# Reordering the seven Strassen-Winograd products of both feed-forward matmuls, with one fewer accumulator

A Trainium2 kernel in Tile, reviewed for correctness before it was run.

## The reference

~~~python
import math
import jax
import jax.numpy as jnp
from jax import lax
import numpy as np
D_MODEL = 1024
BATCH = 1
SEQ = 2048
DEPTH = 1
DEC_BATCH = 8
DEC_SEQ = 8
PAST_LEN = 16384
PAGE_SIZE = 128
MIX_WIDTH = D_MODEL
HGRN_WIDTH = MIX_WIDTH // 2
CONV_WIDTH = MIX_WIDTH - HGRN_WIDTH
HGRN_HEAD_DIM = 128
HGRN_HEADS = HGRN_WIDTH // HGRN_HEAD_DIM
CONV_K = 3
D_FF = 4 * D_MODEL
CHUNK = 64
PROJ_WIDTH = 4 * HGRN_WIDTH + 3 * CONV_WIDTH
SPLITS = (HGRN_WIDTH, 2 * HGRN_WIDTH, 3 * HGRN_WIDTH, 4 * HGRN_WIDTH,
          4 * HGRN_WIDTH + CONV_WIDTH, 4 * HGRN_WIDTH + 2 * CONV_WIDTH)
ALPHA = float((2 * DEPTH) ** 0.25)
BETA = float((8 * DEPTH) ** -0.25)
LN_EPS = 1e-5
RMS_EPS = 1e-6
kernel_name = "hgrn2_shortconv_hybrid_step"
def _layer_norm(x, g, b):
    xf = x.astype(jnp.float32)
    mu = jnp.mean(xf, axis=-1, keepdims=True)
    xc = xf - mu
    var = jnp.mean(xc * xc, axis=-1, keepdims=True)
    y = xc * lax.rsqrt(var + LN_EPS) * g.astype(jnp.float32) + b.astype(jnp.float32)
    return y.astype(x.dtype)
def _hgrn2(q, log_f, k, v, s0):
    bsz, t_len, n_h, d_k = q.shape
    d_v = v.shape[-1]
    c = math.gcd(t_len, CHUNK)
    n = t_len // c
    def to_chunks(a):
        return jnp.moveaxis(a.reshape(bsz, n, c, *a.shape[2:]), 1, 0)
    causal = jnp.tril(jnp.ones((c, c), dtype=bool))[None, :, :, None, None]
    def step(s_prev, inp):
        qc, lfc, kc, vc = inp
        b = jnp.cumsum(lfc, axis=1)
        o_inter = jnp.einsum('bthk,bhkv->bthv', qc * jnp.exp(b), s_prev)
        diff = b[:, :, None] - b[:, None, :]
        decay = jnp.exp(jnp.where(causal, diff, -jnp.inf))
        scores = jnp.einsum('bthk,btshk,bshk->bhts', qc, decay, kc)
        o_intra = jnp.einsum('bhts,bshv->bthv', scores, vc)
        b_last = b[:, -1]
        k_dec = kc * jnp.exp(b_last[:, None] - b)
        s_new = jnp.exp(b_last)[..., None] * s_prev + jnp.einsum('bshk,bshv->bhkv', k_dec, vc)
        return s_new, o_inter + o_intra
    s_fin, o = lax.scan(step, s0, (to_chunks(q), to_chunks(log_f), to_chunks(k), to_chunks(v)))
    o = jnp.moveaxis(o, 0, 1).reshape(bsz, t_len, n_h, d_v)
    return o, s_fin
def _layer(x, s_hgrn, conv_buf, lb, w_in, conv_w, onorm_g, w_out,
           ln1_g, ln1_b, w_ff1, w_ff2, ln2_g, ln2_b):
    bsz, t_len, _ = x.shape
    f32 = jnp.float32
    proj = jnp.einsum('btd,dp->btp', x, w_in)
    q, f_pre, i_val, g, gate_b, gate_c, h = jnp.split(proj, SPLITS, axis=-1)
    shp = (bsz, t_len, HGRN_HEADS, HGRN_HEAD_DIM)
    qh = jax.nn.silu(q.astype(f32)).reshape(shp)
    lbh = lb.reshape(HGRN_HEADS, HGRN_HEAD_DIM)
    log_f = jnp.logaddexp(jnp.log(lbh), jnp.log1p(-lbh) + jax.nn.log_sigmoid(f_pre.astype(f32).reshape(shp)))
    kh = -jnp.expm1(log_f)
    vh = i_val.astype(f32).reshape(shp)
    o, s_new = _hgrn2(qh, log_f, kh, vh, s_hgrn.astype(f32))
    o = o * lax.rsqrt(jnp.mean(o * o, axis=-1, keepdims=True) + RMS_EPS)
    o = o.reshape(bsz, t_len, HGRN_WIDTH) * onorm_g.astype(f32) * jax.nn.silu(g.astype(f32))
    u = gate_c * h
    full = jnp.concatenate([conv_buf.astype(u.dtype), u], axis=1)
    conv_out = sum(conv_w[j] * full[:, j:j + t_len] for j in range(CONV_K))
    yc = gate_b * conv_out
    new_buf = full[:, t_len:]
    mix = jnp.einsum('btm,md->btd', jnp.concatenate([o.astype(x.dtype), yc], axis=-1), w_out)
    x = _layer_norm(ALPHA * x + mix, ln1_g, ln1_b)
    hid = jnp.square(jax.nn.relu(jnp.einsum('btd,df->btf', x, w_ff1)))
    x = _layer_norm(ALPHA * x + jnp.einsum('btf,fd->btd', hid, w_ff2), ln2_g, ln2_b)
    return x, s_new, new_buf
def setup_inputs(seed: int = 0) -> dict:
    key = jax.random.key(seed)
    ks = jax.random.split(key, 16)
    nrm = jax.random.normal
    x_prompt = nrm(ks[0], (BATCH, SEQ, D_MODEL), jnp.float32)
    x_sample = nrm(ks[1], (DEC_BATCH, DEC_SEQ, D_MODEL), jnp.float32)
    state_hgrn = 0.5 * nrm(ks[2], (DEPTH, DEC_BATCH, HGRN_HEADS, HGRN_HEAD_DIM, HGRN_HEAD_DIM), jnp.float32)
    state_conv = 0.5 * nrm(ks[3], (DEPTH, DEC_BATCH, CONV_K - 1, CONV_WIDTH), jnp.float32)
    col_scale = jnp.concatenate([
        jnp.ones((2 * HGRN_WIDTH,), jnp.float32), jnp.full((HGRN_WIDTH,), BETA, jnp.float32),
        jnp.ones((HGRN_WIDTH + 2 * CONV_WIDTH,), jnp.float32), jnp.full((CONV_WIDTH,), BETA, jnp.float32)])
    w_in = nrm(ks[4], (DEPTH, D_MODEL, PROJ_WIDTH), jnp.float32) * (D_MODEL ** -0.5) * col_scale
    lb_logits = nrm(ks[5], (DEPTH, HGRN_WIDTH), jnp.float32)
    conv_w = nrm(ks[6], (DEPTH, CONV_K, CONV_WIDTH), jnp.float32) * (CONV_K ** -0.5)
    onorm_g = 1.0 + 0.01 * nrm(ks[7], (DEPTH, HGRN_WIDTH), jnp.float32)
    w_out = nrm(ks[8], (DEPTH, MIX_WIDTH, D_MODEL), jnp.float32) * (MIX_WIDTH ** -0.5) * BETA
    ln1_g = 1.0 + 0.01 * nrm(ks[9], (DEPTH, D_MODEL), jnp.float32)
    ln1_b = 0.01 * nrm(ks[10], (DEPTH, D_MODEL), jnp.float32)
    w_ff1 = nrm(ks[11], (DEPTH, D_MODEL, D_FF), jnp.float32) * (D_MODEL ** -0.5) * BETA
    w_ff2 = nrm(ks[12], (DEPTH, D_FF, D_MODEL), jnp.float32) * (D_FF ** -0.5) * BETA
    ln2_g = 1.0 + 0.01 * nrm(ks[13], (DEPTH, D_MODEL), jnp.float32)
    ln2_b = 0.01 * nrm(ks[14], (DEPTH, D_MODEL), jnp.float32)
    return {"x_prompt": x_prompt, "x_sample": x_sample,
            "state_hgrn": state_hgrn, "state_conv": state_conv,
            "w_in": w_in, "lb_logits": lb_logits, "conv_w": conv_w, "onorm_g": onorm_g,
            "w_out": w_out, "ln1_g": ln1_g, "ln1_b": ln1_b,
            "w_ff1": w_ff1, "w_ff2": w_ff2, "ln2_g": ln2_g, "ln2_b": ln2_b}
def reference(x_prompt, x_sample, state_hgrn, state_conv, w_in, lb_logits, conv_w, onorm_g,
              w_out, ln1_g, ln1_b, w_ff1, w_ff2, ln2_g, ln2_b):
    p = jax.nn.softmax(lb_logits.astype(jnp.float32), axis=0)
    cum = jnp.cumsum(p, axis=0)
    lower_bounds = cum - cum[0:1]
    yp, ys = x_prompt, x_sample
    hp_list, cp_list, hs_list, cs_list = [], [], [], []
    for l in range(DEPTH):
        weights = (w_in[l], conv_w[l], onorm_g[l], w_out[l], ln1_g[l], ln1_b[l],
                   w_ff1[l], w_ff2[l], ln2_g[l], ln2_b[l])
        s0 = jnp.zeros((BATCH, HGRN_HEADS, HGRN_HEAD_DIM, HGRN_HEAD_DIM), jnp.float32)
        b0 = jnp.zeros((BATCH, CONV_K - 1, CONV_WIDTH), x_prompt.dtype)
        yp, hp, cp = _layer(yp, s0, b0, lower_bounds[l], *weights)
        ys, hs, cs = _layer(ys, state_hgrn[l], state_conv[l], lower_bounds[l], *weights)
        hp_list.append(hp.astype(x_prompt.dtype))
        cp_list.append(cp.astype(x_prompt.dtype))
        hs_list.append(hs.astype(state_hgrn.dtype))
        cs_list.append(cs.astype(state_conv.dtype))
    new_hgrn_prompt = jnp.stack(hp_list, axis=0)
    new_conv_prompt = jnp.stack(cp_list, axis=0)
    new_hgrn_sample = jnp.stack(hs_list, axis=0)
    new_conv_sample = jnp.stack(cs_list, axis=0)
    return (yp, ys, new_hgrn_prompt, new_conv_prompt, new_hgrn_sample, new_conv_sample)
_first_inputs = setup_inputs
def setup_inputs(seed=0):
    import zlib
    import numpy as np
    out = dict(_first_inputs(seed))
    spreads = {}
    factors = {}
    for name, (base, spread) in spreads.items():
        noise = np.random.default_rng([zlib.crc32(name.encode()), seed]).standard_normal(out[name].shape)
        drawn = base * np.exp(spread * noise) if base else spread * noise
        out[name] = jnp.asarray(drawn.astype(out[name].dtype))
    for name, factor in factors.items():
        out[name] = (out[name] * factor).astype(out[name].dtype)
    return out
_narrow_inputs = setup_inputs
def setup_inputs(seed=0):
    out = dict(_narrow_inputs(seed))
    wider = {'onorm_g': 12.0, 'ln1_g': 6.37, 'ln1_b': 6.49, 'ln2_g': 6.17, 'ln2_b': 6.46}
    for name, times in wider.items():
        mean = out[name].mean()
        out[name] = (mean + times * (out[name] - mean)).astype(out[name].dtype)
    return out
_drawn_inputs = setup_inputs
def setup_inputs(seed=0):
    import zlib
    import numpy as np
    out = dict(_drawn_inputs(seed))
    spreads = {}
    factors = {}
    for name, (base, spread) in spreads.items():
        noise = np.random.default_rng([zlib.crc32(name.encode()), seed]).standard_normal(out[name].shape)
        drawn = base * np.exp(spread * noise) if base else spread * noise
        out[name] = jnp.asarray(drawn.astype(out[name].dtype))
    for name, factor in factors.items():
        out[name] = (out[name] * factor).astype(out[name].dtype)
    return out
~~~

## The kernel before

This version passed the check below.

Parts that the change does not touch are left out, as marked.

~~~python
from contextlib import ExitStack
from itertools import chain
import numpy as np
import concourse.bass as bass
import concourse.tile as tile
from concourse import mybir
from concourse._compat import with_exitstack
F32 = mybir.dt.float32
F32R = mybir.dt.float32r
U8 = mybir.dt.uint8
AF = mybir.ActivationFunctionType
ALU = mybir.AluOpType
AX = mybir.AxisListType
P = 128
D = 1024
KT = D // P
SEQ = 2048
TB = 512
NB = SEQ // TB
NC = TB // P
NS = 64
SB = 1
NH = 4
NF = 32
FC = 4
ALPHA = float(2.0 ** 0.25)
LN_EPS = 1e-5
RMS_EPS = 1e-6
SLOT = TB + NS
NSLOT = 29
NCH = NF // FC
RAW = {"B11": 0, "B21": 1, "B12": 2, "B22": 3}
SUMS = ("T1", "T2", "T3", "T4")
PRODUCTS = (("T4", "D"), ("B11", "A"), ("B21", "C"), ("T2", "A"), ("T1", "B"), ("T3", "A"), ("B22", "B"))
SLOT_OF = {"B21": 3, "B11": 1, "T4": 2, "T2": 2, "T1": 1, "B22": 3, "T3": 0}
INTO = {"C": {"B21": ((2, 0, 1),)}, "D": {"T4": ((0, 0, 1),)},
        "A": {"B11": ((2, 0, 1),), "T2": ((2, 1, -1),), "T3": ((0, 1, -1), (0, 0, 1))},
        "B": {"T1": ((0, 1, -1),), "B22": ((2, 1, -1),)}}
SAMPLE = {"B21": (1, ((0, 1),)), "B11": (0, ((0, 1), (1, -1))), "T1": (0, ((1, 1),)), "B22": (1, ((1, 1),))}
X_PLACES = (("T4", 6), ("B11", 6), ("B21", 6), ("T3", 6), ("B22", 5))
QUARTER = {"B11": (0, 0), "B21": (1, 0), "B12": (0, 1), "B22": (1, 1)}
NPLAIN = 2
NPART = 4
SUMMED = {"T2": ("T4", 2, 0, 2), "T1": ("B11", 1, 2, 1), "B22": ("B21", 3, 2, 3)}
M_ORDER = (4, 5, 6, 7, 0, 1, 2, 3)
@with_exitstack
def hybrid_step(ctx, tc, a, o):
    nc = tc.nc
    v, s, g, te = nc.vector, nc.scalar, nc.gpsimd, nc.tensor
    cst = ctx.enter_context(tc.tile_pool(name="cst", bufs=1))
    pool = ctx.enter_context(tc.tile_pool(name="pool", bufs=1))
    scratch = ctx.enter_context(tc.tile_pool(name="scratch", bufs=1, space=bass.MemoryType.DRAM))
    psum = ctx.enter_context(tc.tile_pool(name="psum", bufs=8, space=bass.MemoryType.PSUM))
    count = [0]
    def new(shape, tag, bufs, dt=F32, of=None):
        count[0] += 1
        return (of or pool).tile(list(shape), dt, tag=tag, bufs=bufs, name=f"{tag}{count[0]}")
    phase = {}
    def enter(name):
        if phase:
            phase["pool"].__exit__(None, None, None)
        phase["in"] = name[0]
        phase["pool"] = tc.tile_pool(name=name, bufs=1, reuse_waits="tile")
        phase["of"] = phase["pool"].__enter__()
    def S(shape=(P, SLOT), dt=F32):
        assert phase["in"] == "m"
        return new(shape, "S", NSLOT, dt, phase["of"])
    def TMP():
        return S((P, 4, P)) if phase["in"] == "m" else new((P, 4, P), "tmp", 2, F32, phase["of"])
    def TOK(dt=F32):
        return new((P, D), "tok", 8, dt)
    def X():
        return [[new((P, 4, SLOT), "X", 4, F32R) for _ in range(2)] for _ in range(2)]
    def SM(shape):
        return new(shape, "sm", 16)
    def SQ(shape):
        return new(shape, "sq", 10, F32, phase["of"])
    def PS(shape=(P, 512)):
        count[0] += 1
        return psum.tile(list(shape), F32, tag="ps", bufs=8, name=f"ps{count[0]}")
    ident = cst.tile([P, P], F32, name="ident")
    masks = cst.tile([P, 7, NC * 64], U8, name="masks")
    ones = cst.tile([P, P], F32R, name="ones")
    smask = cst.tile([NS, 8], F32, name="smask")
    small = cst.tile([P, 36], F32, name="small")
    lnb = cst.tile([P, 2, D], F32, name="lnb")
    nhalf = cst.tile([P, NH], F32, name="nhalf")
    tick = cst.tile([P, 1], F32, name="tick")
    halo = cst.tile([P, 4, 2], F32, name="halo")
    lw = cst.tile([P, 6, NH], F32, name="lw")
    lbl, onorm, convw = small[:, 0:4], small[:, 4:8], small[:, 8:20]
    lngt, lnbt = small[:, 20:28], small[:, 28:36]
    lb, omlb = lw[:, 4, :], lw[:, 5, :]
    enter("m0")
    mask_f = S((P, 7, 64))
    def load_constants():
        nc.sync.dma_start(small, a["small"])
        nc.sync.dma_start(ident, a["ident"])
        nc.sync.dma_start(mask_f, a["masks"])
        nc.sync.dma_start(smask, a["smask"])
        g.memset(nhalf, -0.5)
        g.memset(halo, 0.0)
        g.memset(ones.bitcast(F32), 1.0)
    def constants():
        v.tensor_reduce(lw[:, 0, :], lbl.unsqueeze(2), axis=AX.X, op=ALU.max)
        v.tensor_tensor(lw[:, 1, :], lbl, lw[:, 0, :], ALU.subtract)
        s.activation(lw[:, 2, :], lw[:, 1, :], AF.Exp)
        v.tensor_reduce(lw[:, 3, :], lw[:, 2, :].unsqueeze(2), axis=AX.X, op=ALU.add)
        v.reciprocal(lw[:, 0, :], lw[:, 3, :])
        v.tensor_tensor(lw[:, 1, :], lw[:, 2, :], lw[:, 0, :], ALU.mult)
        v.tensor_tensor(lb, lw[:, 1, :], lw[:, 1, :], ALU.subtract)
        v.tensor_scalar(omlb, lb, -1.0, 1.0, ALU.mult, ALU.add)
        v.tensor_copy(masks.rearrange("p l (c t) -> p l c t", c=NC),
                      mask_f.unsqueeze(2).to_broadcast([P, 7, NC, 64]))
    later = []
    def flush():
        for _ in range(len(later)):
            later.pop(0)()
    def flush_all():
        while later:
            flush()
    def split(hi, lo, src):
        s.activation(hi, src, AF.Copy)
        later.append(lambda: v.tensor_tensor(lo, src, hi.bitcast(F32), ALU.subtract))
    units, handles, stages = [], {}, {}
    at = {"dma": 0, "split": 0}
# ... lines 127 to 139 left out
    def unit_split():
# ... lines 141 to 159 left out
        def low():
            wl = TOK(F32R) if spare else new((P, D), "wl", 4, F32R)
            if scale is None:
                v.tensor_tensor(wl, st, wh.bitcast(F32), ALU.subtract)
            else:
                v.scalar_tensor_tensor(wl, st, scale, wh.bitcast(F32), ALU.mult, ALU.subtract)
            handles[i] = (wh, wl)
        later.append(low)
    def ahead(i):
        flush()
        while at["split"] < min(len(units), i):
            flush()
            if at["dma"] < min(len(units), at["split"] + 3):
# ... lines 173 to 211 left out
    def layer_norm2(z, n, dst):
# ... lines 213 to 215 left out
        def a2():
            v.scalar_tensor_tensor(z[:n], z[:n], st[0][:n, 12:13], lnb[:n, 0, :], ALU.subtract, ALU.mult)
        def a3():
            v.scalar_tensor_tensor(z[:n], z[:n], st[0][:n, 15:16], lnb[:n, 1, :], ALU.mult, ALU.add)
# ... lines 220 to 224 left out
    def x_units(b):
# ... lines 226 to 236 left out
        def use_s(st):
# ... lines 238 to 241 left out
            for i in range(2):
                hi, lo = (x[i][:, :, TB:TB + NS] for x in xt[b])
                split(hi, lo, src[:, 4 * i:4 * i + 4, :])
        return [(a["xt"][b, u], D, lambda st, u=u: use(st, u)) for u in range(4)] + ([(a["xst"], KT * NS, use_s)] if b == SB else [])
    def w_in(i):
        return add_unit(a["w_in"][i])
    sums1 = [{k: scratch.tile([P, 2, D // 2], F32, tag=f"{k}_a{c}", bufs=1, name=f"{k}_a{c}") for k in SUMS}
             for c in range(NCH)]
    sums = [{k: scratch.tile([P, D], F32, tag=f"{k}_b{c}", bufs=1, name=f"{k}_b{c}") for k in SUMS} for c in range(NCH)]
# ... lines 251 to 258 left out
    def make_sums(at, cs):
        for to, of, acc in (("T1", "B11", False), ("T3", "B22", False), ("T1", "B12", True), ("T3", "B12", True),
                            ("T2", "T3", False), ("T2", "B11", True), ("T4", "T2", False), ("T4", "B21", True)):
            for c in cs:
                if acc:
# ... lines 264 to 266 left out
                yield
    def hold(x):
        g.tensor_tensor(tick, x, x, ALU.add)
    making = (None for pair in zip(make_sums(quarter2, range(NPART)), make_sums(quarter1, range(NPART, NCH))) for _ in pair)
    making1 = chain(make_sums(quarter2, range(NPART, NCH)), make_sums(quarter1, range(NPLAIN, NPART)))
    for b in range(NB):
# ... lines 273 to 287 left out
        for part in range(NCH // NPART):
            ff1, ff2 = [], []
            cs = range(part * NPART, (part + 1) * NPART)
            for c in cs:
                if b == 0 and NPLAIN <= c < NPART:
                    ff1 += [(f, c, add_unit(a["w_ff1"][f])) for f in range(c * FC, c * FC + FC)]
                elif c >= NPLAIN:
                    ff1 += [(step, c, add_unit(quarter1(c, step))) for step, _ in PRODUCTS]
            if b == NB - 1:
                cs = [c for c in cs if c < NCH - 1]
            for step, _ in PRODUCTS:
                for c in cs:
                    ff2.append((step, c, add_unit(quarter2(c, step))))
                    if (step, c) in X_PLACES and nx:
                        src, cols, use = nx.pop(0)
                        add_unit(src, cols=cols, use=use)
# ... lines 304 to 312 left out
    for b in range(NB):
        pl = plan[b]
        samp = b == SB
        ncols = TB + (NS if samp else 0)
        segs = [(0, 512)] if not samp else [(0, 256), (256, 320)]
        nt = NC + (1 if samp else 0)
        tsz = [P] * NC + ([NS] if samp else [])
        tcol = [c * P for c in range(nt)]
        if b > 0:
            flush_all()
            enter(f"m{b}")
        if b == 0:
            while at["split"] < 7:
                if at["split"] >= 6:
                    unit_dma()
# ... lines 328 to 332 left out
        tot7 = SM((P, NH, NC))
        tot3 = SM((P, NH, 8)) if samp else None
        sscs, skds = {}, {}
        vg = {}
# ... lines 337 to 348 left out
        def m1():
            for i in range(8):
                h, isf = i // 2, i % 2
                banks = yield from ptile(pl["m1"][i])
                if not isf:
# ... lines 354 to 356 left out
                    def silu(h=h, q=q, sg=sg, banks=banks):
                        for (c0, n), ps in zip(segs, banks):
                            v.tensor_tensor(q[:, c0:c0 + n], ps[:, :n], sg[:, c0:c0 + n], ALU.mult)
                        qs[h] = q
                    later.append(silu)
                else:
                    sp, sn = S(), S()
# ... lines 364 to 369 left out
                    fs[h], ks[h] = sp, sn
                    later.append(lambda h=h: ready.append(h))
                yield
        def m2():
            for part in range(2):
# ... lines 375 to 388 left out
                for t in range(nt):
# ... lines 390 to 393 left out
                    if t == NC:
                        up = upper(banks[t])
                        def gate_s(z=z, up=up, ps=banks[t], part=part):
# ... lines 397 to 402 left out
                            gates.append(True)
                        later.append(gate_s)
                    elif part == 0:
                        s.activation(vg[t][:n, 0:512], banks[t][:n, :], AF.Copy)
                    else:
                        s.activation(vg[t][:n, 512:1024], banks[t][:n, :], AF.Sigmoid)
                        def gate(z=vg[t][:n, 512:1024], ps=banks[t][:n, :]):
                            v.tensor_tensor(z, ps, z, ALU.mult)
                            gates.append(True)
                        later.append(gate)
            xpair.clear()
        ych, ycl = [], []
        ycp = S((P, 4, P), F32R) if samp else None
        def m3():
            for ct in range(4):
# ... lines 418 to 438 left out
                def taps(t=t, u=u, us=us, w0=w0, w1=w1, w2=w2, ct=ct):
                    v.scalar_tensor_tensor(t[:, 0:TB], u[:, 1:1 + TB], w1, t[:, 0:TB], ALU.mult, ALU.add)
                    v.scalar_tensor_tensor(t[:, 0:TB], u[:, 2:2 + TB], w2, t[:, 0:TB], ALU.mult, ALU.add)
                    if samp:
                        ts_ = t[:, TB:TB + NS].rearrange("p (b t) -> p b t", t=8)
                        v.tensor_scalar(ts_, us[:, :, 0:8], w0, None, ALU.mult)
                        v.scalar_tensor_tensor(ts_, us[:, :, 1:9], w1, ts_, ALU.mult, ALU.add)
                        v.scalar_tensor_tensor(ts_, us[:, :, 2:10], w2, ts_, ALU.mult, ALU.add)
                        nc.gpsimd.dma_start(o["cs"][ct], us[:, :, 8:10])
                later.append(taps)
                yield
                banks = yield from ptile(pl["m3"][ct][2])
# ... lines 451 to 453 left out
                split(hi[:, :TB], lo[:, :TB], t[:, :TB])
                if samp:
                    split(ycp[:, ct, 0:NS], ycp[:, ct, NS:P], t[:, TB:ncols])
                ych.append(hi)
# ... lines 458 to 461 left out
        def head(h):
# ... lines 463 to 467 left out
            sch = sc.rearrange("p c t -> p (c t)")
            if samp:
                ssc = SQ((P, NS))
                sscs[h] = ssc
# ... lines 472 to 475 left out
            def sample_scores(lev):
                if not samp or lev > 2:
                    return
                ps = PS()
# ... lines 480 to 483 left out
                L = 1 << lev
# ... lines 485 to 491 left out
            def decay(lev):
                nonlocal cur, off, end
                L = 1 << lev
# ... lines 495 to 506 left out
                cur, off = tt, noff
                if samp and lev == 2:
                    v.tensor_copy(tot3[:, h, :], tt[:, noff + TB // 8:noff + TB // 8 + 8])
            class Sums:
# ... lines 511 to 519 left out
                def low(self):
                    self.lo = S((P, self.n), F32R)
                    v.tensor_tensor(self.lo, self.p, self.hi.bitcast(F32), ALU.subtract)
                def sums(self):
                    ps = PS()
# ... lines 525 to 553 left out
            for lev in range(2, 7):
                ps = PS((P, NC, P))
                L = 1 << lev
# ... lines 557 to 577 left out
            kds[h] = kd
            if samp:
                ps2 = PS()
                te.transpose(ps2[:NS, :P], k[:, TB:TB + NS], ident)
# ... lines 582 to 585 left out
        def out_stages(c, pso, n):
            ms = SM((P, 12))
            og = S((P, NH, P))
            for h in range(NH):
                s.activation(og[:n, h, :], pso[:n, h, :], AF.Square, scale=float(P ** -0.5),
                             accum_out=ms[:n, h:h + 1])
            yield
# ... lines 593 to 610 left out
        def chunks():
            nonlocal carry
            while len(kds) < NH or len(vg) < nt:
                yield
            sts = [carry]
# ... lines 616 to 631 left out
            if b == NB - 1:
                nc.gpsimd.dma_start(o["hp"].rearrange("h k v -> k h v"), carry)
            while len(gates) < nt:
                yield
            live = []
            c = 0
            smp = sample() if samp else None
            while c < NC or live or smp:
                for gen in list(live):
                    if next(gen, 0) == 0:
                        live.remove(gen)
                if c < NC:
# ... lines 644 to 654 left out
                    c += 1
                elif smp:
                    r = next(smp, 0)
                    if r == 0:
                        smp = None
                    elif r is not None:
                        gen = out_stages(NC, r, NS)
                        next(gen)
# ... lines 663 to 702 left out
        def recur():
            live, nxt = [], 0
            while live or nxt < NH:
                if nxt < NH and nxt in ready:
                    live.append(head(nxt))
                    nxt += 1
# ... lines 709 to 726 left out
        for i, _ in enumerate(main()):
            rec_step()
            if b == 0 and i >= 6:
                if i == 6:
                    hold(ks[0][:, 0:1])
                next(making, 0)
                next(making, 0)
            if b == 1 and i % 2 == 0:
                next(making1, 0)
            if i >= 16 and i % (3 if samp else 4) == 0:
                rec_step()
            if i % 2 == 0:
                pump()
        while bg:
            pump()
        norm_weights(0)
# ... lines 743 to 747 left out
        def norm_steps(tl):
# ... lines 749 to 775 left out
            for i, t in enumerate(tl):
                steps[i][0].append(lambda t=t: stats(t))
                steps[i + 1][0].append(lambda t=t: scale(t))
                for k in range(2):
                    steps[at_][1].append(lambda t=t, k=k: flip(t, k))
                    steps[at_ + 1][0].append(lambda t=t, k=k: part(t, k))
                    at_ += 1 if tsz[t] == P else k
            return steps
# ... lines 784 to 795 left out
        def drain():
            while lnq:
                before()
                after()
# ... lines 800 to 813 left out
        def twice(passes, i):
# ... lines 815 to 817 left out
                ahead(us[min(2, len(us) - 1)][1] + 1)
                yield held.pop()
            for j, (x, u) in enumerate(us):
                w = weights(u, 1 if i == 0 and j == len(us) - 1 else 0)
                if i == 0 and j >= len(us) - 2:
                    held.append((x, w))
                yield x, w
        for ps_i, tl in enumerate(pl["tiles"]):
            for t in tl:
                n = tsz[t]
                x1[t] = TOK()
                src = a["x"][b * TB + t * P:b * TB + t * P + n, :] if t < NC else a["xs"]
                nc.sync.dma_start(x1[t][:n, :], src)
            banks = {(t, dh): PS() for t in tl for dh in range(2)}
            for i, (m, (wh, wl)) in enumerate(twice(pl["m4"], ps_i)):
                before()
                if m < 4:
                    while not all(t in cath for t in tl):
                        rec_step()
                    flush()
                for t in tl:
                    cs = slice(tcol[t], tcol[t] + P)
                    for dh in range(2):
                        ds_ = slice(dh * 512, dh * 512 + 512)
                        if t == NC:
                            mm_pair(banks[t, dh], cath[t][:, m, :] if m < 4 else ycp[:, m - 4, :],
                                    wh[:, ds_], wl[:, ds_], i == 0, i == 7)
                        else:
                            lh, ll = ((cath[t][:, m, :], catl[t][:, m, :]) if m < 4
                                      else (ych[m - 4][:, cs], ycl[m - 4][:, cs]))
                            mm3(banks[t, dh], lh, ll, wh[:, ds_], wl[:, ds_], i == 0, i == 7)
                rec_step()
                after()
            for t in tl:
                n = tsz[t]
                for dh in range(2):
                    ds_ = slice(dh * 512, dh * 512 + 512)
                    add_sum(x1[t][:n, ds_], banks[t, dh], t, True)
            drain()
            lnq += norm_steps(tl)
        cath, catl, ych, ycl = {}, {}, [], []
        flush_all()
        enter(f"f{b}")
        raw, hid, written = {}, {}, [0] * NCH
        def F(shape, tag, bufs, dt=F32):
            return new(shape, tag, bufs, dt, phase["of"])
        rs = {}
        def sample_values(c, f):
            part = c // NPART
            if part not in rs:
                rs[part] = TOK().rearrange("p (f t) -> p f t", t=NS)
            return rs[part][:, f % (NPART * FC):f % (NPART * FC) + 2, :]
        def values(c):
            if c not in raw:
                raw[c] = F((P, 4, 2, 256), "raw", NPART)
            return raw[c]
        def chunk_done(c):
            r = raw[c]
            later.append(lambda: v.tensor_tensor(r[:, 0], r[:, 1], r[:, 0], ALU.subtract))
        def ff1(f, w, sg):
            wh, wl = w
            before()
            c, odd, q = f // FC, f % FC // 2, f % 2
            r = values(c)[:, 2 * odd:2 * odd + 2, q, :]
            banks = [PS() for _ in sg]
            for k in range(KT):
                for (c0, n), ps in zip(sg, banks):
                    mm3(ps[:, :n], wh[:, k * P:(k + 1) * P], wl[:, k * P:(k + 1) * P],
                        x1h[k][:, c0:c0 + n], x1l[k][:, c0:c0 + n], k == 0, k == KT - 1)
            for (c0, n), ps in zip(sg, banks):
                m = min(c0 + n, TB) - c0
                z = r[:, c0 // 256:(c0 + m) // 256]
                s.activation(z, ps[:, :m].rearrange("p (s t) -> p s t", t=256), AF.Relu)
                s.activation(z, z, AF.Square)
                if n > m:
                    z = sample_values(c, f - q)[:, q, :]
                    s.activation(z, ps[:, m:n], AF.Relu)
                    s.activation(z, z, AF.Square)
                written[c] += n
            if written[c] == 4 * ncols:
                chunk_done(c)
            after()
        xq = {"B21": [x[1][:, :, 256:] for x in x1g], "B11": [x[0][:, :, 256:] for x in x1g],
              "T4": [x[1][:, :, 0:256] for x in x1g]}
        def sum_steps():
            (h0, h1), (l0, l1) = ([x[:, :, 0:256] for x in y] for y in x1g)
            sa = F((P, 2, 4, 256), "raw", NPART)
            s1, s2 = sa[:, 0], sa[:, 1]
            r1, r2 = xr[0][:, 0], xr[0][:, 1]
            def parts(key, src, wide, half, tiles):
                xq[key] = tiles
                split(*(x[:, :, 0:256] for x in tiles), src)
                if wide and samp:
                    for x, y in zip(tiles, x1g):
                        s.activation(x[:, :, 256:], y[half][:, :, TB:TB + NS].bitcast(F32), AF.Copy)
            def wide():
                return [F((P, 4, 256 + NS), "sw", 4, F32R) for _ in range(2)]
            v.tensor_tensor(s1, h1, h0, ALU.subtract)
            yield
            v.tensor_tensor(s1, s1, l1, ALU.add)
            v.tensor_tensor(s1, s1, l0, ALU.subtract)
            yield
            v.scalar_tensor_tensor(s2, s1, -1.0, r1, ALU.mult, ALU.subtract)
            parts("T2", s2, False, 0, [TOK(F32R).rearrange("p (k t) -> p k t", k=4) for _ in range(2)])
            yield
            parts("T1", s1, True, 0, wide())
            v.tensor_tensor(r1, r1, h0, ALU.subtract)
            yield
            v.tensor_tensor(r1, r1, l0, ALU.subtract)
            parts("T3", r1, False, 0, [F((P, 4, 256), "sn", 2, F32R) for _ in range(2)])
            yield
            v.scalar_tensor_tensor(r2, r2, -1.0, s2, ALU.mult, ALU.subtract)
            parts("B22", r2, True, 1, wide())
            xr.clear()
            yield
        def relu2(z):
            s.activation(z, z, AF.Relu)
            s.activation(z, z, AF.Square)
        fb = {}
        def ff1_product(step, c, w):
            wh, wl = w
            before()
            r = values(c)
            k = to[step]
            if k not in fb:
                if samp and k != "D":
                    fb[k] = [PS()[:, :256 + NS] for _ in range(2)]
                else:
                    ps = PS((P, 2, 256))
                    fb[k] = [ps[:, q, :] for q in range(2)] + [ps]
                first = True
            else:
                first = False
            banks_ = fb[k]
            xh_, xl_ = xq[step]
            n = 256 + NS if samp and step in SAMPLE else 256
            for kk in range(4):
                for q in range(2):
                    cs = slice(q * 512 + kk * P, q * 512 + kk * P + P)
                    mm3_on(banks_[q][:, :n], wh[:, cs], wl[:, cs], xh_[:, kk, :n], xl_[:, kk, :n],
                           first and kk == 0 and (q == 0 or len(banks_) == 2), kk == 3)
            def out(slot, op):
                pairs_ = [(r[:, slot], banks_[2])] if len(banks_) == 3 else [(r[:, slot, q], banks_[q][:, :256]) for q in range(2)]
                for z, ps in pairs_:
                    if op < 2:
                        s.activation(z, ps, AF.Copy, scale=(1.0, -1.0)[op])
                    else:
                        v.tensor_tensor(z, z, ps, (ALU.add, ALU.subtract)[op - 2])
            def sout(half, op):
                if samp:
                    z = sample_values(c, c * FC + 2 * half)
                    for q in range(2):
                        ps = banks_[q][:, 256:]
                        if op < 2:
                            s.activation(z[:, q, :], ps, AF.Copy, scale=(1.0, -1.0)[op])
                        else:
                            v.tensor_tensor(z[:, q, :], z[:, q, :], ps, ALU.add)
                    if op == 2:
                        later.append(lambda: relu2(z))
            if step == "T4":
                out(0, 0)
            elif step == "B11":
                out(1, 0)
                sout(0, 0)
                sout(1, 1)
            elif step == "B21":
                out(1, 2)
                sout(0, 2)
                later.append(lambda: relu2(r[:, 1]))
            elif step == "T2":
                out(3, 1)
            elif step == "T1":
                out(2, 1)
            elif step == "T3":
                out(2, 3)
                out(0, 2)
                later.append(lambda: relu2(r.rearrange("p (a b) q t -> p a b q t", b=2)[:, :, 0]))
            else:
                out(3, 3)
                sout(1, 2)
                later.append(lambda: relu2(r[:, 3]))
                fb.clear()
                if b < NB - 1 or c < NCH - 1:
                    later.append(lambda: chunk_done(c))
            after()
        to = dict(PRODUCTS)
        for f, w in twice(pl["f0"], 0):
            ff1(f, w, [(0, 256)])
        drain()
        flush()
        making_sums = sum_steps()
        for _ in range(6):
            lnq += [([lambda: next(making_sums, 0)], [])]
        for f, w in twice(pl["f0"], 1):
            ff1(f, w, [(256, ncols - 256)])
        drain()
        for t, dh in ((2, 0), (3, 0), (0, 0), (1, 0), (2, 1), (3, 1), (0, 1), (1, 1), (4, 0), (4, 1)):
            if t < nt:
                lnq += [([lambda t=t, dh=dh: affine(t, dh)], [])]
                if b and len(lnq) % 3 == 2:
                    lnq.append(([], []))
        queue = []
        def prepare():
            if not queue:
                return
            step, c = queue.pop(0)
            r = raw[c]
            x = r[:, SLOT_OF[step]]
            h, l = F((P, 2, 256), "h", 3, F32R), F((P, 2, 256), "l", 3, F32R)
            split(h, l, x)
            hid[step, c] = (h, l)
            if step in SUMMED:
                assert (step, c) in summed
            seen.add((step, c))
            if step == PRODUCTS[-1][0]:
                del raw[c]
        summed, seen, sumq = set(), set(), []
        def sum_rows():
            k, c = sumq.pop(0)
            need, to_, of, less = SUMMED[k]
            assert (need, c) in seen
            summed.add((k, c))
            r = raw[c]
            later.append(lambda: v.scalar_tensor_tensor(r[:, to_], r[:, of], -1.0, r[:, less], ALU.mult, ALU.subtract))
        touched = set()
        def add_to(t, dh, bank, sign):
            z = x1[t][:, dh * 512:dh * 512 + 512]
            op = ALU.add if sign > 0 else ALU.subtract
            if (t, dh) in touched:
                v.tensor_tensor(z, z, bank, op)
            else:
                touched.add((t, dh))
                v.scalar_tensor_tensor(z, z, ALPHA, bank, ALU.mult, op)
        slow = []
        def sample_sums(bank, into):
            up = upper(bank)
            v.tensor_tensor(up, up, bank[:NS, :], ALU.add)
            def add(dh, sign):
                z = x1[NC][:NS, dh * 512:dh * 512 + 512]
                op = ALU.add if sign > 0 else ALU.subtract
                if (NC, dh) in touched:
                    v.tensor_tensor(z, z, up, op)
                else:
                    touched.add((NC, dh))
                    v.scalar_tensor_tensor(z, z, ALPHA, up, ALU.mult, op)
            for dh, sign in into:
                slow.append(lambda dh=dh, sign=sign: add(dh, sign))
        for part, (ff1_units, ff2_units) in enumerate(pl["parts"]):
            queue += [(step, c) for step, c, _ in ff2_units]
            for i, (step, c, u) in enumerate(ff1_units):
                if part == 1 and i in (4, 12):
                    norm_weights(1, (i // 8,))
                if len(ff1_units) - 5 <= i < len(ff1_units) - 3:
                    prepare()
                if b == 0 and part == 0:
                    if i == 0:
                        for _ in making:
                            pass
                    ff1(step, weights(u), segs)
                    hold(values(c)[:, 0, 0, 0:1])
                    next(making1, 0)
                    next(making1, 0)
                else:
                    ff1_product(step, c, weights(u))
                    if b == 0 and i < 8:
                        hold(values(c)[:, 0, 0, 0:1])
                        next(making1, 0)
            drain()
            if part == 1:
                xq.clear()
            sumq += [(k, c) for k in SUMMED for c in sorted({c for _, c, _ in ff2_units})]
            nsum = 0
            spairs = []
            squeue = [c * FC + 2 * SAMPLE[step][0] for step, c, _ in ff2_units if samp and step in SAMPLE]
            def sample_rows():
                if squeue:
                    f = squeue.pop(0)
                    hp = F((P, 2, P), "hp", 2, F32R)
                    split(hp[:, :, 0:NS], hp[:, :, NS:P], sample_values(f // FC, f))
                    spairs.append(hp)
            banks = {}
            sample_rows()
            cfirst, clast = ff2_units[0][1], ff2_units[-1][1]
            for n_, (step, c, u) in enumerate(ff2_units):
                w = weights(u)
                for _ in range(2 if len(slow) > 4 else 1):
                    if slow:
                        later.append(slow.pop(0))
                while sumq and (nsum * 3 + 6) // 2 <= n_:
                    sum_rows()
                    nsum += 1
                parts = [tuple(x[:, q * 512:q * 512 + 512] for x in w) for q in range(2)]
                prepare()
                if step in SAMPLE:
                    sample_rows()
                if pl["last"] and step == PRODUCTS[-1][0] and c >= NCH - 3:
                    if c == NCH - 3:
                        last = [F((P, 4, 2, 256), "raw", NPART, F32R) for _ in range(2)]
                    for x in ((0, 2), (1, 3))[c - NCH + 3]:
                        split(last[0][:, x], last[1][:, x], raw[NCH - 1][:, x])
                k = to[step]
                first = k not in banks
                if first:
                    banks[k] = [PS() for _ in range(2)]
                h, l = hid.pop((step, c))
                if b == 0 and n_ % 3 == 0:
                    hold(h[:, 0, 0:1].bitcast(F32))
                    next(making1, 0)
                for p in range(2):
                    cs = slice(p * P, p * P + P)
                    for q, (rh, rl) in enumerate(parts):
                        mm3_on(banks[k][p], h[:, q, cs], l[:, q, cs], rh, rl, first and q == 0, c == clast and q == 1)
                if samp and step in SAMPLE:
                    if c == cfirst:
                        ys = PS()
                    hp = spairs.pop(0)
                    for q, (rh, rl) in enumerate(parts):
                        mm_pair(ys, hp[:, q, :], rh, rl, c == cfirst and q == 0, c == clast and q == 1)
                if c == clast:
                    for t0, dh, sign in INTO[k][step]:
                        for p in range(2):
                            slow.append(lambda z=(t0 + p, dh, banks[k][p], sign): add_to(*z))
                    if samp and step in SAMPLE:
                        sample_sums(ys, SAMPLE[step][1])
            flush_all()
            while slow:
                slow.pop(0)()
        def dst(t):
            return o["y"][b * TB + t * P:b * TB + t * P + tsz[t], :] if t < NC else o["ys"]
        if b == NB - 1:
            c = NCH - 1
            ws = [weights(u) for u in pl["last"]]
            flush_all()
            h, l = last
            sts = [SM((P, 17)) for _ in range(nt)]
            def scaled(t):
                st = sts[t]
                v.scalar_tensor_tensor(st[:, 16:17], st[:, 12:13], -1.0, st[:, 15:16], ALU.mult, ALU.mult)
                s.activation(x1[t], x1[t], AF.Identity, scale=st[:, 15:16], bias=st[:, 16:17])
            def stored(t):
                for dh in range(2):
                    ds_ = slice(dh * 512, dh * 512 + 512)
                    z = x1[t][:, ds_]
                    v.tensor_tensor(z, z, lnb[:, 0, ds_], ALU.mult)
                    g.tensor_tensor(z, z, lnb[:, 1, ds_], ALU.add)
                    nc.sync.dma_start(dst(t)[:, ds_], z)
            for t in range(nt):
# ... lines 1165 to 1181 left out
            s.activation(lo, lo, AF.Identity, scale=st[:, 15:16], bias=st[:, 16:17])
            v.scalar_tensor_tensor(hi, hi, st[:, 12:13], lnb[:, 0, 512:], ALU.subtract, ALU.mult)
            v.scalar_tensor_tensor(hi, hi, st[:, 15:16], lnb[:, 1, 512:], ALU.mult, ALU.add)
            nc.sync.dma_start(dst(t)[:, 512:], hi)
# ... lines 1186 to 1192 left out
def _masks():
    m = np.zeros((P, 7, 64), np.float32)
    for lev in range(5):
        L = 1 << lev
# ... lines 1197 to 1240 left out
_OUTS = {"y": (SEQ, D), "ys": (NS, D), "hp": (NH, P, P), "cp": (P, 4, 2), "hs": (8, NH, P, P), "cs": (4, P, 8, 2)}
def kernel(**inputs):
# ... lines 1243 to 1246 left out
    a = {k: nc.dram_tensor(f"in_{k}", x.shape, mybir.dt.from_np(x.dtype), kind="ExternalInput").ap()
         for k, x in arrays.items()}
    o = {k: nc.dram_tensor(f"out_{k}", sh, F32, kind="ExternalOutput").ap() for k, sh in _OUTS.items()}
# ... lines 1250 to 1263 left out
~~~

## The change

The T4 product moves from first to last and accumulates into bank set A behind B11, T2 and T3, so the separate D accumulator disappears from both feed-forward layers. In the first layer the last quadrant then comes straight out of PSUM through Relu and Square. In the second layer `chunk_done` now forms A22 − A21, and the operand sums of T2 and T3 are derived in place in slot 1. The sum schedule, the places of the next block's x loads and the pacing `hold` follow the new order.

~~~diff
--- before.py
+++ after.py
@@ -30,19 +30,18 @@
 NSLOT = 29
 NCH = NF // FC
 RAW = {"B11": 0, "B21": 1, "B12": 2, "B22": 3}
 SUMS = ("T1", "T2", "T3", "T4")
-PRODUCTS = (("T4", "D"), ("B11", "A"), ("B21", "C"), ("T2", "A"), ("T1", "B"), ("T3", "A"), ("B22", "B"))
-SLOT_OF = {"B21": 3, "B11": 1, "T4": 2, "T2": 2, "T1": 1, "B22": 3, "T3": 0}
-INTO = {"C": {"B21": ((2, 0, 1),)}, "D": {"T4": ((0, 0, 1),)},
-        "A": {"B11": ((2, 0, 1),), "T2": ((2, 1, -1),), "T3": ((0, 1, -1), (0, 0, 1))},
-        "B": {"T1": ((0, 1, -1),), "B22": ((2, 1, -1),)}}
+PRODUCTS = (("B11", "A"), ("B21", "C"), ("T2", "A"), ("T1", "B"), ("T3", "A"), ("B22", "B"), ("T4", "A"))
+SLOT_OF = {"B21": 3, "B11": 1, "T4": 2, "T2": 1, "T1": 0, "B22": 3, "T3": 1}
+INTO = {"C": {"B21": ((2, 0, 1),)}, "B": {"T1": ((0, 1, -1),), "B22": ((2, 1, -1),)},
+        "A": {"B11": ((2, 0, 1),), "T2": ((2, 1, -1),), "T3": ((0, 1, -1),), "T4": ((0, 0, 1),)}}
 SAMPLE = {"B21": (1, ((0, 1),)), "B11": (0, ((0, 1), (1, -1))), "T1": (0, ((1, 1),)), "B22": (1, ((1, 1),))}
-X_PLACES = (("T4", 6), ("B11", 6), ("B21", 6), ("T3", 6), ("B22", 5))
+X_PLACES = (("B11", 6), ("B21", 6), ("T1", 6), ("B22", 6), ("T4", 5))
 QUARTER = {"B11": (0, 0), "B21": (1, 0), "B12": (0, 1), "B22": (1, 1)}
 NPLAIN = 2
 NPART = 4
-SUMMED = {"T2": ("T4", 2, 0, 2), "T1": ("B11", 1, 2, 1), "B22": ("B21", 3, 2, 3)}
+SUMMED = {"T2": ("B11", 1, 0, 1), "B22": ("B21", 3, 1, 3), "T3": ("T2", 1, 1, 2)}
 M_ORDER = (4, 5, 6, 7, 0, 1, 2, 3)
 @with_exitstack
 def hybrid_step(ctx, tc, a, o):
     nc = tc.nc
@@ -872,9 +871,9 @@
                 raw[c] = F((P, 4, 2, 256), "raw", NPART)
             return raw[c]
         def chunk_done(c):
             r = raw[c]
-            later.append(lambda: v.tensor_tensor(r[:, 0], r[:, 1], r[:, 0], ALU.subtract))
+            later.append(lambda: v.tensor_tensor(r[:, 0], r[:, 2], r[:, 0], ALU.subtract))
         def ff1(f, w, sg):
             wh, wl = w
             before()
             c, odd, q = f // FC, f % FC // 2, f % 2
@@ -939,9 +938,9 @@
             before()
             r = values(c)
             k = to[step]
             if k not in fb:
-                if samp and k != "D":
+                if samp:
                     fb[k] = [PS()[:, :256 + NS] for _ in range(2)]
                 else:
                     ps = PS((P, 2, 256))
                     fb[k] = [ps[:, q, :] for q in range(2)] + [ps]
@@ -958,9 +957,11 @@
                            first and kk == 0 and (q == 0 or len(banks_) == 2), kk == 3)
             def out(slot, op):
                 pairs_ = [(r[:, slot], banks_[2])] if len(banks_) == 3 else [(r[:, slot, q], banks_[q][:, :256]) for q in range(2)]
                 for z, ps in pairs_:
-                    if op < 2:
+                    if op == 4:
+                        s.activation(z, ps, AF.Relu)
+                    elif op < 2:
                         s.activation(z, ps, AF.Copy, scale=(1.0, -1.0)[op])
                     else:
                         v.tensor_tensor(z, z, ps, (ALU.add, ALU.subtract)[op - 2])
             def sout(half, op):
@@ -973,11 +974,9 @@
                         else:
                             v.tensor_tensor(z[:, q, :], z[:, q, :], ps, ALU.add)
                     if op == 2:
                         later.append(lambda: relu2(z))
-            if step == "T4":
-                out(0, 0)
-            elif step == "B11":
+            if step == "B11":
                 out(1, 0)
                 sout(0, 0)
                 sout(1, 1)
             elif step == "B21":
@@ -989,14 +988,16 @@
             elif step == "T1":
                 out(2, 1)
             elif step == "T3":
                 out(2, 3)
-                out(0, 2)
-                later.append(lambda: relu2(r.rearrange("p (a b) q t -> p a b q t", b=2)[:, :, 0]))
-            else:
+                later.append(lambda: relu2(r[:, 2]))
+            elif step == "B22":
                 out(3, 3)
                 sout(1, 2)
                 later.append(lambda: relu2(r[:, 3]))
+            else:
+                out(0, 4)
+                s.activation(r[:, 0], r[:, 0], AF.Square)
                 fb.clear()
                 if b < NB - 1 or c < NCH - 1:
                     later.append(lambda: chunk_done(c))
             after()
@@ -1079,9 +1080,9 @@
                     next(making1, 0)
                 else:
                     ff1_product(step, c, weights(u))
                     if b == 0 and i < 8:
-                        hold(values(c)[:, 0, 0, 0:1])
+                        hold(values(c)[:, 1, 0, 0:1])
                         next(making1, 0)
             drain()
             if part == 1:
                 xq.clear()
@@ -1102,9 +1103,9 @@
                 w = weights(u)
                 for _ in range(2 if len(slow) > 4 else 1):
                     if slow:
                         later.append(slow.pop(0))
-                while sumq and (nsum * 3 + 6) // 2 <= n_:
+                while sumq and nsum + 3 <= n_:
                     sum_rows()
                     nsum += 1
                 parts = [tuple(x[:, q * 512:q * 512 + 512] for x in w) for q in range(2)]
                 prepare()
~~~

## The check

The check is the build for the chip, then a run in the instruction-level simulator with its race detector on. The run must end, and the outputs must be finite and agree with the reference within bounds. The ways it can end:

A. it passes
B. a data race: two accesses to the same memory (SBUF, PSUM or DRAM) that nothing orders, a PSUM bank conflict among them
C. a semaphore race: a wait that different increments can meet, or an increment or clear that is not ordered with a wait and can change what the wait sees
D. deadlock or hang: instructions wait on each other for ever, whether the build finds the cycle, the simulator stops, or the run times out
E. NaN or inf turns up in an output or on the way
F. wrong values: finite, but they differ from the reference by more than the check allows
G. a read of memory that was never written or still holds another tile's data, or an access out of bounds
H. the build refuses the kernel: no space, an operand or instruction that the hardware rules do not allow, or a check of the builder such as low-precision accumulation
I. the chip stops the program with an error

## The review, before the run

**Algebra, first layer.** With s1 = A22−A21, S2 = −s1−A11 and S3 = A11−A21, bank A holds P1, then U2 = P1+P6, then U3 = U2+P7. The old code made slot 0 as T4 + U3, which is now A after T4. `out(0, 4)` applies Relu to exactly that, and Square follows. Slot 2 = −P5−U3 is complete at T3 and slot 3 at B22. Safe.

**Algebra, second layer.** `r[:, 2] - r[:, 0]` gives s1 in slot 0, which T1 reads.
- T2 `(1, 0, 1)`: r1 = −s1−A11 = S2.
- B22 `(3, 1, 3)`: r3 = −S2−A12, the same operand as before.
- T3 `(1, 1, 2)`: r1 = −S2−A22 = A11−A21 = S3.
- T4 reads slot 2, which nothing overwrites.

INTO sends U3 to (0,1) negated and U3+T4 to (0,0). Every quadrant matches the old result.

**Overwriting slot 1.** This is the place of least trust, since r1 is in turn A11, S2 and S3. `sumq` runs all T2 sums, then B22, then T3, so B22 reads S2 before S3 replaces it. Sum j is queued at n_ = j+3, and `prepare` at n_ takes entry n_+2.
- Four chunks: T2 sums at 3–6, splits at 6–9. B22 sums at 7–10, splits at 18–21. T3 sums at 11–14, splits at 14–17.
- Three chunks (last block): T2 sums at 3–5, splits at 4–6. T3 sums at 9–11, splits at 10–12.

The slack is a single iteration in the last case. The sum sits in `later`, and the next `weights(u)` precedes `prepare`. `ahead` opens with `flush()`. `weights` itself is not shown, but the old sample `hp` pairs already needed a flush between consecutive iterations. The asserts on `seen` and `summed` hold. Each split's low half enters `later` before the sum that overwrites its source.

**Partial reads of open banks.** The `slow` adds must be emitted before the same bank accumulates again.
- Four chunks: B11 ends at 3, its adds run at 5 and 6, T2 starts at 8. T2's adds run at 13 and 14, T3 starts at 16. T1's run at 17 and 18, B22 starts at 20. T3's run at 21 and 22, T4 starts at 24.
- Three chunks: adds at 4 and 5 before 6; 10 and 11 before 12; 13 and 14 before 15; 16 and 17 before 18.
- Sample block: four entries after B11 pop one per trip, and A's two reads come first.

**PSUM.** First layer: three banks per chunk, or six with samples (was four or seven). Second layer: six plus `ys`. This is within eight. With samples A is two 320-column banks and T4 uses 256 columns. Start flags still fire only on first use of a bank set, and `fb.clear()` moved to T4.

**Uninitialised reads.** Slot 0 is now written last, so the product-path `hold` moved to slot 1, which `out(1, 0)` writes in B11. At i = 7 it reads chunk 5 right after its own B11. The plain path still writes slot 0 first. `chunk_done` reads slot 2 after its `relu2` was flushed, and the plain path calls it only after all four rows are written.

**Tile lifetimes.** x1g half 1 is now read through T4 of chunk 7. The first two x units appear to need only the half-0 pair; units for half 1 come later, the third moving from entry 10 to 14. All five x places occur in unit order. `raw[c]` is deleted at T4's split, after every sum; `last` gets its two slots at entry 19, as before.

**DRAM sums.** `making` is exhausted before part 0. `making1` reaches its 32 second-layer steps by i = 5 of part 1. Neither depends on product order.

**Samples.** `squeue` follows the unit order. The first `hp` low half is flushed by the first `weights(u)`.

**Numerics.** S3 gains two fp32 roundings, at the sizes of s1 and S2, which is negligible.

A 0.91, B 0.01, C 0.005, D 0.02, E 0.005, F 0.035, G 0.01, H 0.004, I 0.001.
Forecast: A

## The result

The version passed the check. It also gave the right result on a Trainium2 chip.

## An earlier try

An earlier version of this change read memory that it had not written, or went out of bounds:

~~~text
RuntimeError: Attempt to read data for sbuf tensor raw614_3930 (id: 507) accessed memory that's potentially conflicting with
  - raw359_2363 (line 56, id: 286)
~~~

From that version to this one:

~~~diff
--- before.py
+++ after.py
@@ -34,19 +34,19 @@
 PRODUCTS = (("B11", "A"), ("B21", "C"), ("T2", "A"), ("T1", "B"), ("T3", "A"), ("B22", "B"), ("T4", "A"))
 SLOT_OF = {"B21": 3, "B11": 1, "T4": 2, "T2": 1, "T1": 0, "B22": 3, "T3": 1}
 INTO = {"C": {"B21": ((2, 0, 1),)}, "B": {"T1": ((0, 1, -1),), "B22": ((2, 1, -1),)},
         "A": {"B11": ((2, 0, 1),), "T2": ((2, 1, -1),), "T3": ((0, 1, -1),), "T4": ((0, 0, 1),)}}
 SAMPLE = {"B21": (1, ((0, 1),)), "B11": (0, ((0, 1), (1, -1))), "T1": (0, ((1, 1),)), "B22": (1, ((1, 1),))}
 X_PLACES = (("B11", 6), ("B21", 6), ("T1", 6), ("B22", 6), ("T4", 5))
 QUARTER = {"B11": (0, 0), "B21": (1, 0), "B12": (0, 1), "B22": (1, 1)}
 NPLAIN = 2
 NPART = 4
-SUMMED = {"T2": ("B11", 1, 0, 1), "T3": ("T2", 1, 1, 2), "B22": ("B21", 3, 1, 3)}
+SUMMED = {"T2": ("B11", 1, 0, 1), "B22": ("B21", 3, 1, 3), "T3": ("T2", 1, 1, 2)}
 M_ORDER = (4, 5, 6, 7, 0, 1, 2, 3)
 @with_exitstack
 def hybrid_step(ctx, tc, a, o):
     nc = tc.nc
     v, s, g, te = nc.vector, nc.scalar, nc.gpsimd, nc.tensor
     cst = ctx.enter_context(tc.tile_pool(name="cst", bufs=1))
     pool = ctx.enter_context(tc.tile_pool(name="pool", bufs=1))
     scratch = ctx.enter_context(tc.tile_pool(name="scratch", bufs=1, space=bass.MemoryType.DRAM))
     psum = ctx.enter_context(tc.tile_pool(name="psum", bufs=8, space=bass.MemoryType.PSUM))
@@ -1075,19 +1075,19 @@
                         for _ in making:
                             pass
                     ff1(step, weights(u), segs)
                     hold(values(c)[:, 0, 0, 0:1])
                     next(making1, 0)
                     next(making1, 0)
                 else:
                     ff1_product(step, c, weights(u))
                     if b == 0 and i < 8:
-                        hold(values(c)[:, 0, 0, 0:1])
+                        hold(values(c)[:, 1, 0, 0:1])
                         next(making1, 0)
             drain()
             if part == 1:
                 xq.clear()
             sumq += [(k, c) for k in SUMMED for c in sorted({c for _, c, _ in ff2_units})]
             nsum = 0
             spairs = []
             squeue = [c * FC + 2 * SAMPLE[step][0] for step, c, _ in ff2_units if samp and step in SAMPLE]
             def sample_rows():
@@ -1098,19 +1098,19 @@
                     spairs.append(hp)
             banks = {}
             sample_rows()
             cfirst, clast = ff2_units[0][1], ff2_units[-1][1]
             for n_, (step, c, u) in enumerate(ff2_units):
                 w = weights(u)
                 for _ in range(2 if len(slow) > 4 else 1):
                     if slow:
                         later.append(slow.pop(0))
-                while sumq and (nsum * 3 + 6) // 2 <= n_:
+                while sumq and nsum + 3 <= n_:
                     sum_rows()
                     nsum += 1
                 parts = [tuple(x[:, q * 512:q * 512 + 512] for x in w) for q in range(2)]
                 prepare()
                 if step in SAMPLE:
                     sample_rows()
                 if pl["last"] and step == PRODUCTS[-1][0] and c >= NCH - 3:
                     if c == NCH - 3:
                         last = [F((P, 4, 2, 256), "raw", NPART, F32R) for _ in range(2)]
~~~

## Which parts matter

Each of these was run through the same check:

- the change without its part at lines 34 to 40 (from `PRODUCTS = (("T4", "D"), ("B11", "A"), ("B21", "C"), ("T2", "A"), ("T1`) of the kernel before: read memory that it had not written, or went out of bounds ("RuntimeError: Attempt to read data for sbuf tensor raw616_3934 (id: 507) accessed memory that's potentially conflicting with /   - raw359_2363 (line 57, id: 286)")
- the change without its part at lines 44 to 876 (from `SUMMED = {"T2": ("T4", 2, 0, 2), "T1": ("B11", 1, 2, 1), "B22": ("B21"`) of the kernel before: was refused by the build ("AssertionError:  /   line 1253, in kernel: hybrid_step(tc, a, o) /   line 1108, in hybrid_step: sum_rows()")
- the change without its part at lines 943 to 962 (from `if samp and k != "D":`) of the kernel before: was refused by the build ("IndexError: tuple index out of range /   line 1251, in kernel: hybrid_step(tc, a, o) /   line 1080, in hybrid_step: ff1_product(step, c, weights(u))")

## Why

The evidence is the pass, the earlier try and three runs with one part left out. Together they cover some of the risky places.

**The pacing read.** In the new order slot 0 of a product-path tile is written last, by `out(0, 4)` at T4. `hold` is a real GpSimd read, even though its result only lands in `tick`. `ff1_units` is chunk by chunk, so in part 1 of block 0, where the product path first runs, the trips i = 0 to 7 are all seven products of chunk 4 and then B11 of chunk 5. From the first trip the read must hit a slot that B11 has filled. `out(1, 0)` fills slot 1, and `hold(values(c)[:, 1, 0, 0:1])` reads it.

The earlier try still read slot 0 there, and a read of tile `raw614_3930` hit memory that potentially conflicts with `raw359_2363`. Of the three edits made since then, only this one moves a read off unwritten bytes. The other two reorder sums over rows already filled. The hold edit alone was not run.

The run with the old order restored and the slot 1 hold kept failed with the same kind of message. There T4 came first, so slot 1 was empty at the hold. `chunk_done`, now queued at T4, would also read an empty slot 2. The message does not settle which read tripped first.

**Slot 1 used three times.** Slot 1 holds A11, then S2 = −s1−A11, then S3 = −S2−A22. B22's operand is −S2−A12, so it must be formed while slot 1 still holds S2. `sumq` follows the key order of `SUMMED`, which puts every B22 sum before the first T3 sum. The earlier try listed T3 before B22. B22 would then have read S3, and the assert would not object, since it only asks that B21 was split. That order was not run alone; the earlier try stopped on the read.

**The sum schedule.** A sum's instruction waits in `later` until a flush, which the next trip's `weights` appears to bring (its body is not printed), so it must be queued at least one trip before its split. `prepare` at trip n_ takes entry n_+2.
- With `nsum + 3 <= n_` and three chunks, T2 sums are queued at 3, 4, 5 and split at 4, 5, 6.
- With four chunks, T3 sums are queued at 11 to 14 and split at 14 to 17.
- Under the old formula with three chunks, the third T2 sum is queued at 6 and split at 6. `summed` is marked at once, so the assert passes, but the high half would be taken before the sum runs (not run).
- The new `SUMMED` order under the old formula queues four-chunk T3 sums from 15, after the split at 14, so the assert would stop the build (not run).

**Dependencies of the sums.** With the old `SUMMED` and `chunk_done` put back, the build stopped in `sum_rows`. The old T2 sum needs T4 split first, and T4 is now last. So `assert (need, c) in seen` guards the need of a sum, though not the content of the rows.

**Straight out of PSUM.** T4 now completes bank set A, so Relu can read it directly. Without the `op == 4` branch, `(ALU.add, ALU.subtract)[op - 2]` is indexed at 2, which matches the IndexError. The `k != "D"` test has no effect in the new order, since no product maps to D.

**Reads between partial sums.** Bank A is read after B11, T2 and T3 and then accumulates again. With four chunks the adds for B11 run at trips 5 and 6, and T2 starts at 8. The later gaps are also two trips. The passing run agrees; no run shortened the gap.

The runs do not test the x loads' new places separately, nor the error margin.

## On a chip

The version also gave the right result on a Trainium2 chip, so little is left open for these inputs. What the chip would do with the stale slot read that the simulator refused in the earlier try is not shown. By the Trainium skill's PSUM page, written-bits persist between kernels of one process, so the result on the chip also rests on the first matmul into each bank carrying the start flag. Where two accumulators share a bank (`len(banks_) == 3`), the second is given no flag of its own, since that flag would clear the first one's bits.

## The review in hindsight

The forecast was right. Two steps decided it. The first was "Slot 0 is now written last, so the product-path `hold` moved to slot 1, which `out(1, 0)` writes in B11", checked out to i = 7, which is the last trip of that hold. The earlier try failed in this class of read. The second was that "`sumq` runs all T2 sums, then B22, then T3, so B22 reads S2 before S3 replaces it", with the sum and split trips counted for four chunks and, for T2 and T3, for three.

Slot 1 was named as the place of least trust. That hazard is real, and the earlier try's order of `SUMMED` would have hit it, but the failure the tool reported was a read of bytes not yet written, which fits the pacing read. The review's bridge for the deferred sum, that the old `hp` pairs already needed a flush between trips, was an inference, and the pass agrees with it.

## What to carry to other kernels

When the order of producing steps changes, list every reader of each slot, including reads that exist only to pace other work, and check that the first trip's producer has filled the bytes read. When one slot holds several values in turn, check the order in which the derived values are formed, since an assert that a predecessor was seen does not say what the slot now contains. Count the trips between queuing a deferred operation and its use for the smallest group as well as the usual one.
